# A change to a kernel

A Trainium2 kernel in Tile for eight cores. Each change is traced through the code before it is run; then its result is given, and at the end why.

## The inputs

From the reference program:

~~~python
D_MODEL = 1024
BATCH = 1
SEQ = 1024
DEPTH = 1
HEAD_DIM = 64
N_ATTN_HEADS = 8
N_KV_GROUPS = 2
HEADS_PER_GROUP = N_ATTN_HEADS // N_KV_GROUPS
ATTN_WIDTH = N_ATTN_HEADS * HEAD_DIM
CONV_WIDTH = D_MODEL - ATTN_WIDTH
KV_WIDTH = N_KV_GROUPS * HEAD_DIM
N_BRANCH = 3
CMP_BLOCK = 32
CMP_STRIDE = 16
CMP_HIDDEN = 4 * HEAD_DIM
SEL_BLOCK = 64
SEL_TOPK = 16
WINDOW = 512
Q_BLOCK = 128
CONV_K = 3
D_FF = 4 * D_MODEL
IN_WIDTH = ATTN_WIDTH + 6 * KV_WIDTH + N_BRANCH * N_ATTN_HEADS + 3 * CONV_WIDTH
EPS = 1e-6
NEG = -1e30
FORCE_BONUS = 1e4
kernel_name = "nsa_shortconv_hymba_trunk"
_drawn_inputs = setup_float32
def setup_float32(seed: int = 0) -> dict:
    key = jax.random.key(0)
    ks = jax.random.split(key, 16)
    f32 = jnp.float32
    def nrm(k, shape, scale):
        return jax.random.normal(k, shape, f32) * scale
    return {
        'x': nrm(ks[0], (BATCH, SEQ, D_MODEL), 1.0),
        'g_mix_norm': 1.0 + nrm(ks[1], (DEPTH, D_MODEL), 0.02),
        'w_in': nrm(ks[2], (DEPTH, D_MODEL, IN_WIDTH), D_MODEL ** -0.5),
        'g_q': 1.0 + nrm(ks[3], (DEPTH, HEAD_DIM), 0.02),
        'g_k': 1.0 + nrm(ks[4], (DEPTH, N_BRANCH, HEAD_DIM), 0.02),
        'pe_cmp': nrm(ks[5], (DEPTH, 2, CMP_BLOCK, HEAD_DIM), 0.1),
        'w_cmp1': nrm(ks[6], (DEPTH, 2, CMP_BLOCK * HEAD_DIM, CMP_HIDDEN), (CMP_BLOCK * HEAD_DIM) ** -0.5),
        'b_cmp1': nrm(ks[7], (DEPTH, 2, CMP_HIDDEN), 0.01),
        'w_cmp2': nrm(ks[8], (DEPTH, 2, CMP_HIDDEN, HEAD_DIM), CMP_HIDDEN ** -0.5),
        'b_cmp2': nrm(ks[9], (DEPTH, 2, HEAD_DIM), 0.01),
        'conv_w': nrm(ks[10], (DEPTH, CONV_K, CONV_WIDTH), CONV_K ** -0.5),
        'g_out': 1.0 + nrm(ks[11], (DEPTH, D_MODEL), 0.02),
        'w_o': nrm(ks[12], (DEPTH, D_MODEL, D_MODEL), (2 * DEPTH * D_MODEL) ** -0.5),
        'g_ffn_norm': 1.0 + nrm(ks[13], (DEPTH, D_MODEL), 0.02),
        'w_up': nrm(ks[14], (DEPTH, D_MODEL, D_FF), D_MODEL ** -0.5),
        'w_down': nrm(ks[15], (DEPTH, D_FF, D_MODEL), (2 * DEPTH * D_FF) ** -0.5),
    }
def setup_float32(seed=0):
    import zlib
    import numpy as np
    out = dict(_drawn_inputs(seed))
    spreads = {}
    factors = {'g_mix_norm': 2.831,
     'g_q': 8.0,
     'g_k': 8.0,
     'b_cmp1': 8.0,
     'b_cmp2': 8.0,
     'g_out': 4.544,
     'g_ffn_norm': 4.103}
    for name, (base, spread) in spreads.items():
        noise = np.random.default_rng([zlib.crc32(name.encode()), seed]).standard_normal(out[name].shape)
        drawn = base * np.exp(spread * noise) if base else spread * noise
        out[name] = __import__('jax').numpy.asarray(drawn.astype(out[name].dtype))
    for name, factor in factors.items():
        out[name] = (out[name] * factor).astype(out[name].dtype)
    return out
def setup_inputs():
    return {k: jnp.asarray(v).astype(jnp.bfloat16) for k, v in setup_float32(0).items()}
~~~

## The kernel

This version passes the check below. Parts that the changes do not touch are left out, as marked.

~~~python
import numpy as np
import ml_dtypes
import concourse.bass as bass
from concourse import mybir
from concourse.libnrt import PhysicalAddress
from concourse.replica_groups import get_dma_mask_from_physical, logical_to_physical_core_id
BF = mybir.dt.bfloat16
F16 = mybir.dt.float16
F32 = mybir.dt.float32
AF = mybir.ActivationFunctionType
ALU = mybir.AluOpType
AX = mybir.AxisListType
POOL = mybir.EngineType.Pool
NEG = -1e30
EPS = 1e-6
MS = 128.0
DBG = None
OW = (256, 256, 256, 128, 128)
PB = {"mp": 3, "sp": 2, "o": 2, "cv": 1}
def input_shard_spec():
    return {
        "w_cmp1": (None, "hbm", None, None),
        "pe_cmp": (None, "hbm", None, None),
        "b_cmp1": (None, "hbm", None),
        "w_cmp2": (None, "hbm", None, None),
        "b_cmp2": (None, "hbm", None),
        "conv_w": (None, None, "hbm"),
        "w_up": (None, None, "hbm"),
        "w_down": (None, "hbm", None),
    }
def _tables():
# ... lines 32 to 37 left out
    blk = ((k // 64) == (q // 64)).astype(np.float32)
# ... lines 39 to 41 left out
    cm = np.where((16 * n + 31 <= t) & (n < 63), 0.0, NEG).astype(ml_dtypes.bfloat16)
    aug = np.zeros((8, 7, 3136), np.float32)
# ... lines 44 to 46 left out
    for r in range(8):
# ... lines 48 to 52 left out
        for b, (lo, pos) in enumerate(((1024, tt), (2048, tt), (3072, ce))):
            w = len(pos)
            aug[r, b, lo : lo + w] = MS
# ... lines 56 to 60 left out
    return cbf, cf16, cm, aug.astype(np.float16), flag
def _phys(arm, r):
    node = int(arm) // 128
    return logical_to_physical_core_id(arm.logical - arm.logical % 8 + r, node)
def _peer(arm, r):
    p = _phys(arm, r)
    pa = PhysicalAddress.from_phys(p)
    return dict(pid=pa.pnc, routing_id=pa.rid, dma_engine_mask=get_dma_mask_from_physical(arm.pa.phys, p))
def _masks(arm, src, dests):
    m = {d: get_dma_mask_from_physical(_phys(arm, src), _phys(arm, d)) for d in dests}
    small = min(m.values(), key=lambda v: bin(v).count("1"))
    rest = {v & ~small for v in m.values()} - {0}
    if any(v != small for v in m.values()) and len(rest) == 1:
        m = {d: small if v == small else v & ~small for d, v in m.items()}
    else:
        m = {d: small for d in dests}
    return m
def _fused(cc, arm, r, moves, sem):
    masks = _masks(arm, r, {d for d, _, _ in moves})
    out = []
    for mask in sorted(set(masks.values())):
        pieces = []
        for d, dst, src in moves:
            if masks[d] == mask:
                p = _peer(arm, d)
                to = bass.Dst(dst, rid=p["routing_id"], pnc=p["pid"], write_sem=sem.sem)
                pieces.append(([bass.Src(src)], [to]))
        out.append(bass.RemoteDMATransfer(pieces=pieces, dma_engine_mask=mask))
    cc.remote_dma_fused(out)
def _fused_incs(arm, r, group):
    return sum(bin(_masks(arm, q, group)[r]).count("1") for q in group)
def _incs(arm, senders):
    return sum(bin(get_dma_mask_from_physical(_phys(arm, r), arm.pa.phys)).count("1") for r in senders)
def kernel(tc, ins, outs):
# ... lines 95 to 102 left out
    qa = pid // 2
    sh = pid % 2
    def rsqrt(eng, out, in_, scale):
        nc.scalar.activation(out, in_, AF.Ln, bias=eps_t[0 : out.shape[0], :], scale=scale)
        nc.scalar.activation(out, out, AF.Exp, scale=-0.5)
    from contextlib import ExitStack
    with ExitStack() as es:
        sb = es.enter_context(tc.sbuf_pool(name="sb", bufs=1))
        wk = es.enter_context(tc.sbuf_pool(name="wk", bufs=2))
        ps = es.enter_context(tc.psum_pool(name="ps", bufs=2))
        def T(shape, dt, name, tag=None):
            return sb.tile(shape, dt, name=name, tag=tag or name)
        def bank(name, tag, shape=(128, 512), dt=F32):
            return ps.tile(list(shape), dt, name=name, tag=tag, bufs=PB[tag])
        def dump(name, ap):
            if DBG is None:
                return
            DBG[name] = 1
            d = nc.dram_tensor("dbg_" + name, list(ap.shape), ap.dtype)
            nc.sync.dma_start(out=d.ap() if hasattr(d, "ap") else d[:], in_=ap)
        xt = T([128, 2, 1024], BF, "xt")
        xh = T([18, 1024], BF, "xh")
        xo = T([128, 1024], BF, "xo")
        wq = T([128, 8, 256], BF, "wq")
        wkk = T([128, 8, 2, 64], BF, "wkk")
        wv = T([128, 8, 140], BF, "wv")
        wc = T([128, 8, 128], BF, "wc")
        wcv = T([128, 8, 3, 256], BF, "wcv", tag="tg_wcv")
        cbf = T([128, 384], BF, "cbf")
        cf = T([128, 256], F16, "cf")
        cm = T([64, 1024], BF, "cm")
# ... lines 134 to 136 left out
        w1 = T([128, 16, 256], BF, "w1", tag="tg_w1")
        w2 = T([128, 2, 64], BF, "w2")
# ... lines 139 to 141 left out
        Qa = T([71, 1024], F16, "Qa")
        Ks = T([71, 1024], F16, "Ks")
        Kw = T([71, 1024], F16, "Kw")
        Kc = T([71, 64], F16, "Kc")
        V = T([128, 8, 2, 65], BF, "V")
        Vc = T([64, 65], BF, "Vc")
        G = T([128, 8, 3], F32, "G")
        cmp_in = T([64, 8, 16], F32, "cmp_in")
# ... lines 150 to 156 left out
        ident = cbf[:, 0:128]
        idf = cf[:, 0:128]
        blk = cf[:, 128:256]
        x_d = ins["x"][0]
        wi = ins["w_in"][0].rearrange("(k p) f -> p k f", p=128)
# ... lines 162 to 166 left out
        nc.sync.dma_start(out=xh[0:2, :], in_=x_d[bass.ds((qa * 256 + 1022) % 1024, 2), :])
        nc.sync.dma_start(out=xh[2:18, :], in_=x_d[bass.ds((qa * 256 + 256) % 1024, 16), :])
# ... lines 169 to 173 left out
        aug = d_aug[bass.ds(pid, 1)].rearrange("o p f -> (o p) f")
# ... lines 175 to 178 left out
        nc.sync.dma_start(out=wc[:], in_=wi[:, :, bass.ds(sh * 128 + 512, 128)])
        nc.sync.dma_start(out=w1[:], in_=ins["w_cmp1"][0, 0].rearrange("(i p) h -> p i h", p=128))
        nc.sync.dma_start(out=Kc[64:71, :], in_=aug[:, 3072:3136])
        nc.scalar.dma_start(out=cbf[:], in_=d_cbf[:, :])
        nc.scalar.dma_start(out=cf[:], in_=d_cf16[:, :])
        def rowA(n, src):
            k = src.shape[0]
            nc.gpsimd.dma_start(out=vecA[n : n + k, 0 : src.shape[1]], in_=src)
        def row(n, src, c0=0):
            k = src.shape[0]
            nc.gpsimd.dma_start(out=vecB[n : n + k, c0 : c0 + src.shape[1]], in_=src)
# ... lines 190 to 215 left out
        cc = es.enter_context(
            tc.collective(
                replica_groups=groups,
                shared_outs=[
                    t[:] for t in (Qa, Ks, Kw, V, G, cmp_in, cvT, at, h2p, prt, *ogs)
                ],
# ... lines 222 to 224 left out
        S_QK, S_V, S_CMP, S_CV, S_AT, S_H2 = cc.sems[:6]
        S_PR = cc.sems[7 : 7 + len(OW)]
        S_OUT = cc.sems[7 + len(OW) :]
# ... lines 228 to 230 left out
        def load_conv(src):
            nc.vector.tensor_copy(wcv[0:1, 0, :, 0:1], src.unsqueeze(1).to_broadcast([1, 3, 1]))
            for i in range(3):
                nc.sync.dma_start(out=wcv[:, :, i, :], in_=wi[:, :, bass.ds(sh * 256 + 1304 + 512 * i, 256)])
        def load_wo(src):
            nc.gpsimd.tensor_copy(wo[0:1, 0:8:4, 0:1], src.unsqueeze(1).to_broadcast([1, 2, 1]))
            nc.gpsimd.tensor_copy(wo[64:65, 0, 0:1], src)
            for s in range(2):
                nc.sync.dma_start(
                    out=wo[64 * s : 64 * s + 64, 0:4, :],
                    in_=wo_d[256 * s : 256 * s + 256, :].rearrange("(a d) f -> d a f", d=64),
                )
            nc.sync.dma_start(out=wo[:, 4:8, :], in_=wo_d[512:1024, :].rearrange("(k p) f -> p k f", p=128))
            nc.sync.dma_start(out=xo[:], in_=x_d[bass.ds(pid * 128, 128), :])
        def load_up(eng, src, i0, i1):
            eng.tensor_copy(
                wup[0:1, 0, 256 * i0 : 256 * i1 : 256], src.to_broadcast([1, i1 - i0])
            )
            for i in range(i0, i1):
                nc.sync.dma_start(out=wup[:, :, 256 * i : 256 * i + 256], in_=wu_d[:, :, 256 * i : 256 * i + 256])
        def load_down(src):
            nc.gpsimd.tensor_copy(wdn[0:1, 0:16:2, 0:1], src.unsqueeze(1).to_broadcast([1, 8, 1]))
            for i in range(8):
                nc.sync.dma_start(out=wdn[:, 2 * i : 2 * i + 2, :], in_=wd_d[:, 2 * i : 2 * i + 2, :])
# ... lines 255 to 260 left out
        ss = T([128, 3], F32, "ss")
        rs = T([128, 3], F32, "rs")
        junk = T([128, 2, 1024], BF, "junk")
        hn = T([128, 2, 1024], F16, "hn", tag="tg_hn")
        hh = T([18, 1024], F16, "hh")
        hT = T([128, 8, 274], F16, "hT")
        g_mix = vA[:, 0:8].unsqueeze(2)
        nc.scalar.activation(junk[:, 0, :], xt[:, 0, :], AF.Square, accum_out=ss[:, 0:1])
        nc.vector.scalar_tensor_tensor(
            junk[:, 1, :], xt[:, 1, :], 1.0, xt[:, 1, :], ALU.mult, ALU.mult, accum_out=ss[:, 1:2]
        )
        for t in range(2):
# ... lines 273 to 277 left out
            ts = slice(2 + 128 * t, 130 + 128 * t)
# ... lines 279 to 293 left out
        QT = T([128, 2, 256], F16, "QT")
        KT = T([128, 256], F16, "KT")
        for m in (0, 1, 2):
# ... lines 297 to 300 left out
            sq = wk.tile([128, 256], BF, name="sq")
# ... lines 302 to 304 left out
            rq = wk.tile([128, 256], F32, name="rq")
# ... lines 306 to 315 left out
        vB = T([128, 41], F32, "vB")
# ... lines 317 to 344 left out
        for arm in tc.SwitchCoreId([POOL]):
# ... lines 346 to 365 left out
            )
            cc.wait_inc(S_QK, 2 * _fused_incs(arm, r, mine), acquire=[Ks[:], Kw[:], Qa[:]])
            cc.wait_inc(S_V, _fused_incs(arm, r, mine), acquire=[V[:], G[:]])
        load_conv(KT[0:1, 0:1])
        zc = bank("zc", "mp")
        for k in range(8):
            nc.tensor.matmul(zc[:, 0:272], wc[:, k, :], hT[:, k, 2:274], start=(k == 0), stop=(k == 7))
        B = T([128, 3, 272], F16, "B")
        nc.gpsimd.memset(B[:], 0.0)
        for g in range(2):
            nc.vector.tensor_copy(B[0:64, g, :], zc[64 * g : 64 * g + 64, 0:272])
            nc.vector.tensor_copy(B[64:128, g, 0:271], zc[64 * g : 64 * g + 64, 1:272])
        nc.vector.tensor_copy(B[:, 2, 0:32].rearrange("p (i u) -> p i u", u=2)[:, :, 0], vB[:, 25:41])
        hd = bank("hd", "mp", (128, 2, 3, 16))
# ... lines 380 to 388 left out
        b1 = T([128, 2], F32, "b1")
        nc.vector.tensor_tensor(b1[:], hd[:, :, 2, 0], vB[:, 22:24], ALU.add)
        y = T([128, 2, 32], F32, "y")
        y2 = T([128, 2, 32], F32, "y2")
        gl = T([128, 2, 32], BF, "gl")
# ... lines 394 to 407 left out
        cp = bank("cp", "cv")
        for j in range(2):
            nc.tensor.matmul(cp[0:64, 0:32], w2[:, j, :], gl[:, j, :], start=(j == 0), stop=(j == 1))
        csrc = T([64, 4, 2, 16], F32, "csrc")
# ... lines 412 to 418 left out
        inc = cc.remote_dma_broadcast_einops(
            cmp_in[:],
            csrc[:].rearrange("p a g n -> p (a g) n"),
            remote_sem=S_CMP,
            rearrange="R p S f -> S p R f",
        )
        cc.wait_inc(S_CMP, inc, acquire=[cmp_in[:]])
        load_wo(cmp_in[0:1, 0, 0:1])
        load_up(nc.gpsimd, cmp_in[0:1, 0, 0:1], 0, 4)
        ci = cmp_in[:].rearrange("p (a s) n -> p a s n", s=2)
        ksq = T([64, 64], BF, "ksq")
        nc.scalar.activation(ksq[:].rearrange("p (a n) -> p a n", a=4), ci[:, :, 0, :], AF.Square)
        kcp = bank("kcp", "cv")
        nc.tensor.matmul(kcp[0:64, 0:64], blk[0:64, 0:64], ksq[:], start=True, stop=True)
        kcr = T([64, 64], F32, "kcr")
        rsqrt(None, kcr[:], kcp[0:64, 0:64], 1.0 / 64)
        gk0 = T([64, 1], F32, "gk0")
# ... lines 436 to 444 left out
        vcb = T([64, 64], BF, "vcb")
        nc.vector.tensor_copy(vcb[:].rearrange("p (a n) -> p a n", a=4), ci[:, :, 1, :])
        vcp = bank("vcp", "cv", (128, 1024), BF)
# ... lines 448 to 456 left out
        M_c = cbf[:, 128:256]
        M_f = cbf[:, 256:384]
        osb = T([128, 8, 64], BF, "osb")
        def qk(out, i, kt, s0, s1, win, first=True):
            n = 128 * (s1 - s0)
            masks = []
            if s1 == i + 1:
                masks.append((n - 128, M_c))
            if win and i >= 4 and s0 == i - 4:
                masks.append((0, M_f))
            nc.tensor.matmul(
                out[:, 0:n], Qa[:, 128 * i : 128 * i + 128], kt[:, 128 * s0 : 128 * s1], start=first, stop=not masks
            )
            for mi, (c0, mk) in enumerate(masks):
                nc.tensor.matmul(out[:, c0 : c0 + 128], mk, ident, start=False, stop=(mi == len(masks) - 1))
        def max_pass(c, tiles):
            st = T([128, 2, 3, 2], F32, f"st{c}")
            nc.vector.memset(st[:], -3e38)
            for ti, i in enumerate(tiles):
                n = i + 1
                if n <= 2:
                    mp = bank("mp", "mp")
                    for b, kt in enumerate((Ks, Kw)):
                        qk(mp[:, 128 * n * b : 128 * n * (b + 1)], i, kt, 0, n, b == 1)
                    nc.vector.tensor_reduce(
                        st[:, ti, 0:2, 0],
                        mp[:, 0 : 256 * n].rearrange("p (b k) -> p b k", b=2),
                        axis=AX.X,
                        op=ALU.max,
                    )
                    continue
                for b, (kt, lo) in enumerate(((Ks, 0), (Kw, max(0, i - 4)))):
                    cuts = list(range(lo, n, 4))
                    for si, s0 in enumerate(cuts):
                        s1 = min(n, s0 + 4)
                        mp = bank("mp", "mp")
                        qk(mp, i, kt, s0, s1, b == 1)
                        nc.vector.tensor_reduce(
                            st[:, ti, b, si : si + 1], mp[:, 0 : 128 * (s1 - s0)], axis=AX.X, op=ALU.max
                        )
            t0 = tiles[0]
            mc = bank("mc", "mp", (128, 2, 64))
            for ti, i in enumerate(tiles):
                nc.tensor.matmul(mc[:, ti, :], Qa[:, 128 * i : 128 * i + 128], Kc[:], start=True, stop=False)
                nc.tensor.matmul(
                    mc[:, ti, :], cm[:, 128 * i : 128 * i + 128], ident[0:64, 0:64], start=False, stop=True
                )
            nc.vector.tensor_reduce(st[:, :, 2, 0:1], mc[:], axis=AX.X, op=ALU.max)
            nc.vector.tensor_scalar(st[:, :, 2, 0:1], st[:, :, 2, 0:1], -8e6, None, ALU.max)
            mx = T([128, 2, 3], F32, f"mx{c}")
            nc.vector.tensor_tensor(mx[:].unsqueeze(3), st[:, :, :, 0:1], st[:, :, :, 1:2], ALU.max)
            mh = T([128, 2, 3], F16, f"mh{c}")
            nc.vector.tensor_scalar(mh[:], mx[:], -1.0 / MS, None, ALU.mult)
            mt = bank("mt", "mp")
            for ti in range(2):
                nc.tensor.matmul(mt[64:67, 128 * ti : 128 * ti + 128], mh[:, ti, :], idf, start=True, stop=True)
            nc.scalar.activation(Qa[64:67, 128 * t0 : 128 * t0 + 256], mt[64:67, 0:256], AF.Copy)
        def exp_pass(c, tiles):
            t0, t1 = tiles[0], tiles[1]
            q0c = 128 * t0
            o = bank("o", "o", (128, 3, 2, 65))
            segs = [(0, 0, t0, t1 + 1)]
            for b in (2, 1):
                for kb in range(max(0, t0 - 4) if b == 2 else 0, t1 + 1):
                    segs.append((b, kb, max(kb, t0), (min(kb + 5, t1 + 1) if b == 2 else t1 + 1)))
            groups_ = []
            for sg in segs:
                n = 128 * (sg[3] - sg[2])
                if not groups_ or groups_[-1][0] + n > 512 or groups_[-1][1][-1][0] == 0:
                    groups_.append([0, []])
                groups_[-1][1].append(sg)
                groups_[-1][0] += n
            first = True
            for gi, (tot, gs) in enumerate(groups_):
                sp = bank("sp", "sp")
                P = wk.tile([128, 512], BF, name="P", bufs=4)
                c0 = 0
                for si, (b, kb, i0, i1) in enumerate(gs):
                    n = 128 * (i1 - i0)
                    if b == 0:
                        nc.tensor.matmul(sp[0:64, 0:n], Kc[:], Qa[:, 128 * i0 : 128 * i1], start=True, stop=False)
                        nc.tensor.matmul(
                            sp[0:64, 0:n], ident[0:64, 0:64], cm[:, 128 * i0 : 128 * i1], start=False, stop=True
                        )
                    else:
                        kt = Kw if b == 2 else Ks
                        masks = []
                        if i0 == kb:
                            masks.append((0, M_c))
                        if b == 2 and i1 == kb + 5:
                            masks.append((n - 128, M_f))
                        nc.tensor.matmul(
                            sp[:, c0 : c0 + n],
                            kt[:, 128 * kb : 128 * kb + 128],
                            Qa[:, 128 * i0 : 128 * i1],
                            start=True,
                            stop=not masks,
                        )
                        for mi, (m0, mk) in enumerate(masks):
                            nc.tensor.matmul(
                                sp[:, c0 + m0 : c0 + m0 + 128], ident, mk, start=False, stop=(mi == len(masks) - 1)
                            )
                    c0 += n
                np_ = 64 if gs[0][0] == 0 else 128
                nc.scalar.activation(P[0:np_, 0:tot], sp[0:np_, 0:tot], AF.Exp)
                c0 = 0
                for si, (b, kb, i0, i1) in enumerate(gs):
                    for i in range(i0, i1):
                        last = gi == len(groups_) - 1 and si == len(gs) - 1 and i == i1 - 1
                        rhs = Vc[:] if b == 0 else V[:, kb, 2 - b if b == 2 else 0, :]
                        if b == 2:
                            rhs = V[:, kb, 1, :]
                        nc.tensor.matmul(
                            o[:, b, i - t0, :],
                            P[0:np_, c0 + 128 * (i - i0) : c0 + 128 * (i - i0) + 128],
                            rhs,
                            start=first,
                            stop=last,
                        )
                        first = False
                    c0 += 128 * (i1 - i0)
            rc = T([128, 3, 2], F32, f"rc{c}")
            nc.vector.tensor_scalar(rc[:].unsqueeze(3), o[:, :, :, 64:65], 1e-30, None, ALU.max)
            nc.vector.reciprocal(rc[:], rc[:])
            nc.vector.tensor_tensor(rc[:], rc[:], G[:, t0 : t0 + 2, :].rearrange("p t b -> p b t"), ALU.mult)
            acc = wk.tile([128, 3, 2, 64], F32, name="acc")
            nc.vector.tensor_tensor(
                acc[:], o[:, :, :, 0:64], rc[:].unsqueeze(3).to_broadcast([128, 3, 2, 64]), ALU.mult
            )
            nc.vector.tensor_tensor(acc[:, 0], acc[:, 0], acc[:, 1], ALU.add)
            nc.vector.tensor_tensor(osb[:, t0 : t0 + 2, :], acc[:, 0], acc[:, 2], ALU.add)
        CH = [(6, 7), (4, 5), (2, 3), (0, 1)]
        max_pass(0, CH[0])
        max_pass(1, CH[1])
        exp_pass(0, CH[0])
        cvs = T([128, 2, 2, 128], BF, "cvs")
        for j in range(2):
            zs = []
            for i in range(3):
                z = bank("zcv", "cv")
                for k in range(8):
                    nc.tensor.matmul(
                        z[:, 0:258], wcv[:, k, i, 128 * j : 128 * j + 128], hT[:, k, 0:258], start=(k == 0), stop=(k == 7)
                    )
                zt = wk.tile([128, 258], F32, name=f"zt{i}", bufs=1)
                nc.scalar.activation(zt[:], z[:, 0:258], AF.Copy)
                zs.append(zt)
            zh, zg, zb = zs
            nc.gpsimd.tensor_tensor(zh[:], zg[:], zh[:], ALU.mult)
            ws = []
            for t in range(3):
                wt = wk.tile([128, 256], F32, name=f"cw{t}", bufs=1)
                nc.scalar.activation(
                    wt[:], zh[:, t : t + 256], AF.Copy, scale=vB[:, 16 + 2 * t + j : 17 + 2 * t + j]
                )
                ws.append(wt)
            v0 = ws[0]
            nc.gpsimd.tensor_tensor(v0[:], v0[:], ws[1][:], ALU.add)
            nc.gpsimd.tensor_tensor(v0[:], v0[:], ws[2][:], ALU.add)
            nc.gpsimd.tensor_tensor(
                cvs[:, :, j, :],
                zb[:, 2:258].rearrange("p (s t) -> p s t", s=2),
                v0[:].rearrange("p (s t) -> p s t", s=2),
                ALU.mult,
            )
        dump("cvs", cvs[:])
        for arm in tc.SwitchCoreId([POOL]):
            r = arm.logical % 8
            s = r % 2
            for j in (s, 1 - s):
                cc.remote_dma(cvT[:, 2 * s : 2 * s + 2, :], cvs[:, j], remote_sem=S_CV, **_peer(arm, r - s + j))
            cc.wait_inc(S_CV, _incs(arm, [r, r ^ 1]), acquire=[cvT[:]])
        max_pass(2, CH[2])
        exp_pass(1, CH[1])
        max_pass(3, CH[3])
        exp_pass(2, CH[2])
        exp_pass(3, CH[3])
        dump("osb", osb[:])
        inc = cc.remote_dma_broadcast_einops(
            at[:], osb[:], remote_sem=S_AT, rearrange="R p S f -> S p R f"
        )
        cc.wait_inc(S_AT, inc, acquire=[at[:]])
        load_up(nc.gpsimd, at[0:1, 0, 0:1], 4, 8)
        csq = T([128, 4, 128], BF, "csq")
# ... lines 641 to 676 left out
        xf = T([128, 1024], F32, "xf", tag="tg_xf")
# ... lines 678 to 703 left out
        for side, src in enumerate((h2, h2p)):
            aa = actb[:, side]
            actT.append(aa)
            for f4 in range(4):
# ... lines 708 to 718 left out
                rl = wk.tile([128, 4, 128], BF, name="rl")
                nc.scalar.activation(rl[:], up[:], AF.Relu)
                nc.vector.tensor_tensor(aa[:, 4 * f4 : 4 * f4 + 4, :], rl[:], rl[:], ALU.mult)
        NC_ = len(OW)
        offs = [sum(OW[:i]) for i in range(NC_)]
        def down_pair(i):
            cs = slice(offs[i], offs[i] + OW[i])
            dn = bank("dn", "sp")
            for k in range(16):
                nc.tensor.matmul(dn[:, 0 : OW[i]], actT[1][:, k, :], wdn[:, k, cs], start=(k == 0), stop=(k == 15))
            nc.scalar.activation(psrc[:, cs], dn[:, 0 : OW[i]], AF.Copy)
            for arm in tc.SwitchCoreId([POOL]):
                r = arm.logical % 8
                cc.remote_dma(prt[:, cs], psrc[:, cs], remote_sem=S_PR[i], **_peer(arm, r ^ 1))
                cc.wait_inc(S_PR[i], _incs(arm, [r ^ 1]), acquire=[prt[:, cs]])
# ... lines 734 to 755 left out
~~~

## The check

Each version is built for the chip and then run in the instruction-level simulator with its race detector on. The run must end, and the outputs must be finite and agree with the reference within bounds. A version can fail by a data race, a semaphore race, a deadlock, NaN or inf, wrong values, a read of memory that it has not written, or a refusal by the build. The simulator fills memory that was never written with NaN and refuses most reads of bytes that still belong to an earlier tile. Tile gives a tile its slot at its first write; tiles of one tag take their slots in the order in which the code first writes them, while other ready work may be reordered; a deadlock over slots is found when the kernel is built. The race detector takes semaphore waits and drains, with what follows from them, as order. Queue order serves between TensorE's matmuls and transposes, except in the row-tile case below; on another engine it does not order a compute instruction's write after an earlier compute instruction's read, whatever the distance. It also counts as data races, when nothing orders them, two engines on one PSUM bank and 32-partition quadrant, reads included; two matmuls from different row tiles of one tiling mode into one bank and quadrant; and two Pool instructions in which different Q7 cores both read or both write the same 16 partitions, the cores being counted from each operand's start partition. A wait on an engine's compute instruction covers its earlier compute instructions. Most reads of SBUF or PSUM bytes last written under another tensor's name are refused, padding included.

## Change 1, to the kernel above

~~~diff
--- before.py
+++ after.py
@@ -52,7 +52,8 @@
         aug[r, 6, :1024] = -sl * (tt % 128)
         for b, (lo, pos) in enumerate(((1024, tt), (2048, tt), (3072, ce))):
             w = len(pos)
-            aug[r, b, lo : lo + w] = MS
+            if b < 2:
+                aug[r, b, lo : lo + w] = MS
             aug[r, 3, lo : lo + w] = sl * 128 * (pos // 128)
             aug[r, 4, lo : lo + w] = sl * (pos % 128)
             aug[r, 5:7, lo : lo + w] = 1.0
@@ -164,20 +165,20 @@
         for t in range(2):
             nc.sync.dma_start(out=xt[:, t, :], in_=x_d[bass.ds(qa * 256 + 128 * t, 128), :])
         nc.sync.dma_start(out=wq[:], in_=wi[:, :, bass.ds(sh * 256, 256)])
-        nc.sync.dma_start(out=xh[0:2, :], in_=x_d[bass.ds((qa * 256 + 1022) % 1024, 2), :])
-        nc.sync.dma_start(out=xh[2:18, :], in_=x_d[bass.ds((qa * 256 + 256) % 1024, 16), :])
         for i, t in ((0, wkk), (1, wv)):
             for j in range(2):
                 dst = wkk[:, :, j, :] if i == 0 else wv[:, :, 64 * j : 64 * j + 64]
                 nc.sync.dma_start(out=dst, in_=wi[:, :, bass.ds(sh * 64 + 768 + 128 * (i + 2 * j), 64)])
         nc.sync.dma_start(out=wv[:, :, 128:140], in_=wi[:, :, bass.ds(sh * 12 + 1280, 12)])
+        nc.sync.dma_start(out=xh[0:2, :], in_=x_d[bass.ds((qa * 256 + 1022) % 1024, 2), :])
+        nc.sync.dma_start(out=xh[2:18, :], in_=x_d[bass.ds((qa * 256 + 256) % 1024, 16), :])
         aug = d_aug[bass.ds(pid, 1)].rearrange("o p f -> (o p) f")
         nc.sync.dma_start(out=Ks[64:71, :], in_=aug[:, 1024:2048])
         nc.sync.dma_start(out=Qa[64:71, :], in_=aug[:, 0:1024])
         nc.sync.dma_start(out=Kw[64:71, :], in_=aug[:, 2048:3072])
         nc.sync.dma_start(out=flag[:], in_=d_flag[bass.ds(pid, 1)].rearrange("o p f -> (o p) f"))
-        nc.sync.dma_start(out=wc[:], in_=wi[:, :, bass.ds(sh * 128 + 512, 128)])
-        nc.sync.dma_start(out=w1[:], in_=ins["w_cmp1"][0, 0].rearrange("(i p) h -> p i h", p=128))
+        for i in range(3):
+            nc.sync.dma_start(out=wcv[:, :, i, :], in_=wi[:, :, bass.ds(sh * 256 + 1304 + 512 * i, 256)])
         nc.sync.dma_start(out=Kc[64:71, :], in_=aug[:, 3072:3136])
         nc.scalar.dma_start(out=cbf[:], in_=d_cbf[:, :])
         nc.scalar.dma_start(out=cf[:], in_=d_cf16[:, :])
@@ -228,10 +229,11 @@
         wo_d = ins["w_o"][0]
         wu_d = ins["w_up"][0].rearrange("(k p) f -> p k f", p=128)
         wd_d = ins["w_down"][0].rearrange("(k p) f -> p k f", p=128)
-        def load_conv(src):
-            nc.vector.tensor_copy(wcv[0:1, 0, :, 0:1], src.unsqueeze(1).to_broadcast([1, 3, 1]))
-            for i in range(3):
-                nc.sync.dma_start(out=wcv[:, :, i, :], in_=wi[:, :, bass.ds(sh * 256 + 1304 + 512 * i, 256)])
+        def load_cmp(src):
+            nc.vector.tensor_copy(wc[0:1, 0, 0:1], src)
+            nc.vector.tensor_copy(w1[0:1, 0, 0:1], src)
+            nc.sync.dma_start(out=wc[:], in_=wi[:, :, bass.ds(sh * 128 + 512, 128)])
+            nc.sync.dma_start(out=w1[:], in_=ins["w_cmp1"][0, 0].rearrange("(i p) h -> p i h", p=128))
         def load_wo(src):
             nc.gpsimd.tensor_copy(wo[0:1, 0:8:4, 0:1], src.unsqueeze(1).to_broadcast([1, 2, 1]))
             nc.gpsimd.tensor_copy(wo[64:65, 0, 0:1], src)
@@ -258,7 +260,7 @@
         nc.vector.tensor_copy(vA[:], vps[:, 0:10])
         gq8 = T([128, 1], F32, "gq8")
         nc.vector.tensor_scalar(gq8[:], vA[:, 8:9], 0.125, None, ALU.mult)
-        ss = T([128, 3], F32, "ss")
+        ss = T([128, 4], F32, "ss")
         rs = T([128, 3], F32, "rs")
         junk = T([128, 2, 1024], BF, "junk")
         hn = T([128, 2, 1024], F16, "hn", tag="tg_hn")
@@ -266,15 +268,20 @@
         hT = T([128, 8, 274], F16, "hT")
         g_mix = vA[:, 0:8].unsqueeze(2)
         nc.scalar.activation(junk[:, 0, :], xt[:, 0, :], AF.Square, accum_out=ss[:, 0:1])
+        nc.scalar.activation(junk[:, 1, 0:512], xt[:, 1, 0:512], AF.Square, accum_out=ss[:, 1:2])
         nc.vector.scalar_tensor_tensor(
-            junk[:, 1, :], xt[:, 1, :], 1.0, xt[:, 1, :], ALU.mult, ALU.mult, accum_out=ss[:, 1:2]
-        )
+            junk[:, 1, 512:1024], xt[:, 1, 512:1024], 1.0, xt[:, 1, 512:1024], ALU.mult, ALU.mult, accum_out=ss[:, 3:4]
+        )
+        nc.vector.tensor_tensor(ss[:, 1:2], ss[:, 1:2], ss[:, 3:4], ALU.add)
         for t in range(2):
             rsqrt(None, rs[:, t : t + 1], ss[:, t : t + 1], 1.0 / 1024)
             nc.vector.tensor_scalar(hn[:, t, :], xt[:, t, :], rs[:, t : t + 1], None, ALU.mult)
             tp = bank(f"tp{t}", "mp", (128, 8, 128), F16)
             for k in range(8):
                 nc.tensor.transpose(tp[:, k, :], hn[:, t, 128 * k : 128 * k + 128], idf)
+            wb = bank("wb", "sp")
+            for i in range(5):
+                nc.tensor.matmul(wb[:], idf, hn[:, t, 0:512], start=True, stop=True)
             ts = slice(2 + 128 * t, 130 + 128 * t)
             nc.vector.tensor_tensor(
                 hT[:, 0:5, ts], tp[:, 0:5, :], g_mix[:, 0:5].to_broadcast([128, 5, 128]), ALU.mult
@@ -366,94 +373,7 @@
             )
             cc.wait_inc(S_QK, 2 * _fused_incs(arm, r, mine), acquire=[Ks[:], Kw[:], Qa[:]])
             cc.wait_inc(S_V, _fused_incs(arm, r, mine), acquire=[V[:], G[:]])
-        load_conv(KT[0:1, 0:1])
-        zc = bank("zc", "mp")
-        for k in range(8):
-            nc.tensor.matmul(zc[:, 0:272], wc[:, k, :], hT[:, k, 2:274], start=(k == 0), stop=(k == 7))
-        B = T([128, 3, 272], F16, "B")
-        nc.gpsimd.memset(B[:], 0.0)
-        for g in range(2):
-            nc.vector.tensor_copy(B[0:64, g, :], zc[64 * g : 64 * g + 64, 0:272])
-            nc.vector.tensor_copy(B[64:128, g, 0:271], zc[64 * g : 64 * g + 64, 1:272])
-        nc.vector.tensor_copy(B[:, 2, 0:32].rearrange("p (i u) -> p i u", u=2)[:, :, 0], vB[:, 25:41])
-        hd = bank("hd", "mp", (128, 2, 3, 16))
-        for j in range(2):
-            for i in range(16):
-                nc.tensor.matmul(
-                    hd[:, j],
-                    w1[:, i, 128 * j : 128 * j + 128],
-                    B[:, :, 2 * i : 2 * i + 241 : 16],
-                    start=(i == 0),
-                    stop=(i == 15),
-                )
-        b1 = T([128, 2], F32, "b1")
-        nc.vector.tensor_tensor(b1[:], hd[:, :, 2, 0], vB[:, 22:24], ALU.add)
-        y = T([128, 2, 32], F32, "y")
-        y2 = T([128, 2, 32], F32, "y2")
-        gl = T([128, 2, 32], BF, "gl")
-        nc.vector.tensor_tensor(
-            y[:],
-            hd[:, :, 0:2, :].rearrange("p j g n -> p j (g n)"),
-            b1[:].unsqueeze(2).to_broadcast([128, 2, 32]),
-            ALU.add,
-        )
-        nc.vector.tensor_tensor(y2[:], y[:], y[:], ALU.mult)
-        nc.vector.tensor_scalar(y2[:], y2[:], 0.044715, 1.0, ALU.mult, ALU.add)
-        nc.vector.tensor_tensor(y2[:], y2[:], y[:], ALU.mult)
-        nc.vector.tensor_scalar(y2[:], y2[:], -1.5957691216057308, 80.0, ALU.mult, ALU.min)
-        nc.scalar.activation(y2[:], y2[:], AF.Exp)
-        nc.vector.tensor_scalar(y2[:], y2[:], 1.0, None, ALU.add)
-        nc.vector.reciprocal(y2[:], y2[:])
-        nc.vector.tensor_tensor(gl[:], y[:], y2[:], ALU.mult)
-        cp = bank("cp", "cv")
-        for j in range(2):
-            nc.tensor.matmul(cp[0:64, 0:32], w2[:, j, :], gl[:, j, :], start=(j == 0), stop=(j == 1))
-        csrc = T([64, 4, 2, 16], F32, "csrc")
-        nc.vector.tensor_scalar(
-            csrc[:],
-            cp[0:64, 0:32].rearrange("p (g n) -> p g n", g=2).unsqueeze(1).to_broadcast([64, 4, 2, 16]),
-            vB[0:64, 24:25],
-            None,
-            ALU.add,
-        )
-        inc = cc.remote_dma_broadcast_einops(
-            cmp_in[:],
-            csrc[:].rearrange("p a g n -> p (a g) n"),
-            remote_sem=S_CMP,
-            rearrange="R p S f -> S p R f",
-        )
-        cc.wait_inc(S_CMP, inc, acquire=[cmp_in[:]])
-        load_wo(cmp_in[0:1, 0, 0:1])
-        load_up(nc.gpsimd, cmp_in[0:1, 0, 0:1], 0, 4)
-        ci = cmp_in[:].rearrange("p (a s) n -> p a s n", s=2)
-        ksq = T([64, 64], BF, "ksq")
-        nc.scalar.activation(ksq[:].rearrange("p (a n) -> p a n", a=4), ci[:, :, 0, :], AF.Square)
-        kcp = bank("kcp", "cv")
-        nc.tensor.matmul(kcp[0:64, 0:64], blk[0:64, 0:64], ksq[:], start=True, stop=True)
-        kcr = T([64, 64], F32, "kcr")
-        rsqrt(None, kcr[:], kcp[0:64, 0:64], 1.0 / 64)
-        gk0 = T([64, 1], F32, "gk0")
-        nc.vector.tensor_copy(gk0[:], vB[64:128, 24:25])
-        nc.vector.scalar_tensor_tensor(
-            Kc[0:64, :].rearrange("p (a n) -> p a n", a=4),
-            ci[:, :, 0, :],
-            gk0[:],
-            kcr[:].rearrange("p (a n) -> p a n", a=4),
-            ALU.mult,
-            ALU.mult,
-        )
-        vcb = T([64, 64], BF, "vcb")
-        nc.vector.tensor_copy(vcb[:].rearrange("p (a n) -> p a n", a=4), ci[:, :, 1, :])
-        vcp = bank("vcp", "cv", (128, 1024), BF)
-        nc.tensor.transpose(vcp[0:64, 0:64], vcb[:], ident[0:64, 0:64])
-        nc.vector.memset(Vc[:, 64:65], 1.0)
-        nc.vector.tensor_copy(Vc[:, 0:64], vcp[0:64, 0:64])
-        dump("Kc", Kc[0:64, :])
-        dump("Vc", Vc[:])
-        dump("Qa", Qa[0:64, :])
-        dump("Ks", Ks[0:64, :])
-        dump("V", V[:])
-        dump("G", G[:])
+        load_cmp(KT[0:1, 0:1])
         M_c = cbf[:, 128:256]
         M_f = cbf[:, 256:384]
         osb = T([128, 8, 64], BF, "osb")
@@ -470,7 +390,7 @@
             for mi, (c0, mk) in enumerate(masks):
                 nc.tensor.matmul(out[:, c0 : c0 + 128], mk, ident, start=False, stop=(mi == len(masks) - 1))
         def max_pass(c, tiles):
-            st = T([128, 2, 3, 2], F32, f"st{c}")
+            st = T([128, 2, 2, 2], F32, f"st{c}")
             nc.vector.memset(st[:], -3e38)
             for ti, i in enumerate(tiles):
                 n = i + 1
@@ -495,34 +415,69 @@
                             st[:, ti, b, si : si + 1], mp[:, 0 : 128 * (s1 - s0)], axis=AX.X, op=ALU.max
                         )
             t0 = tiles[0]
-            mc = bank("mc", "mp", (128, 2, 64))
-            for ti, i in enumerate(tiles):
-                nc.tensor.matmul(mc[:, ti, :], Qa[:, 128 * i : 128 * i + 128], Kc[:], start=True, stop=False)
-                nc.tensor.matmul(
-                    mc[:, ti, :], cm[:, 128 * i : 128 * i + 128], ident[0:64, 0:64], start=False, stop=True
-                )
-            nc.vector.tensor_reduce(st[:, :, 2, 0:1], mc[:], axis=AX.X, op=ALU.max)
-            nc.vector.tensor_scalar(st[:, :, 2, 0:1], st[:, :, 2, 0:1], -8e6, None, ALU.max)
-            mx = T([128, 2, 3], F32, f"mx{c}")
+            mx = T([128, 2, 2], F32, f"mx{c}")
             nc.vector.tensor_tensor(mx[:].unsqueeze(3), st[:, :, :, 0:1], st[:, :, :, 1:2], ALU.max)
             mh = T([128, 2, 3], F16, f"mh{c}")
-            nc.vector.tensor_scalar(mh[:], mx[:], -1.0 / MS, None, ALU.mult)
+            nc.gpsimd.memset(mh[:], 0.0)
+            nc.vector.tensor_scalar(mh[:, :, 0:2], mx[:], -1.0 / MS, None, ALU.mult)
             mt = bank("mt", "mp")
             for ti in range(2):
                 nc.tensor.matmul(mt[64:67, 128 * ti : 128 * ti + 128], mh[:, ti, :], idf, start=True, stop=True)
             nc.scalar.activation(Qa[64:67, 128 * t0 : 128 * t0 + 256], mt[64:67, 0:256], AF.Copy)
+        ac = T([128, 8, 64], F32, "ac", tag="wkk")
+        def cmp_pass():
+            mc = bank("mc", "mp", (128, 8, 64))
+            for i in range(8):
+                nc.tensor.matmul(mc[:, i, :], Qa[:, 128 * i : 128 * i + 128], Kc[:], start=True, stop=False)
+                nc.tensor.matmul(
+                    mc[:, i, :], cm[:, 128 * i : 128 * i + 128], ident[0:64, 0:64], start=False, stop=True
+                )
+            sc = T([128, 8], F32, "sc")
+            nc.vector.tensor_reduce(sc[:], mc[:], axis=AX.X, op=ALU.max)
+            mhc = T([128, 8], F16, "mhc")
+            nc.vector.tensor_scalar(mhc[:], sc[:], -8e6, -1.0 / MS, ALU.max, ALU.mult)
+            msr = T([1, 64], F16, "msr")
+            nc.vector.memset(msr[:], MS)
+            Qm = T([1, 1024], F16, "Qm", tag="xh")
+            for h in range(2):
+                mt = bank("mt2", "mp")
+                for i in range(4):
+                    nc.tensor.matmul(
+                        mt[0:1, 128 * i : 128 * i + 128], mhc[:, 4 * h + i : 4 * h + i + 1], idf, start=True, stop=True
+                    )
+                hs = slice(512 * h, 512 * h + 512)
+                nc.scalar.activation(Qm[:, hs], mt[0:1, :], AF.Copy)
+                sp = bank("sp", "sp")
+                nc.tensor.matmul(sp[0:64, :], Kc[:], Qa[:, hs], start=True, stop=False)
+                nc.tensor.matmul(sp[0:64, :], ident[0:64, 0:64], cm[:, hs], start=False, stop=False)
+                nc.tensor.matmul(sp[0:64, :], msr[:], Qm[:, hs], start=False, stop=True)
+                P = wk.tile([128, 512], BF, name="P", bufs=4)
+                nc.scalar.activation(P[0:64, :], sp[0:64, :], AF.Exp)
+                o = bank("oc", "cv", (128, 4, 65))
+                for i in range(4):
+                    nc.tensor.matmul(o[:, i, :], P[0:64, 128 * i : 128 * i + 128], Vc[:], start=True, stop=True)
+                rc = T([128, 4], F32, f"rcc{h}")
+                nc.vector.tensor_scalar(rc[:].unsqueeze(2), o[:, :, 64:65], 1e-30, None, ALU.max)
+                nc.vector.reciprocal(rc[:], rc[:])
+                nc.vector.tensor_tensor(rc[:], rc[:], G[:, 4 * h : 4 * h + 4, 0], ALU.mult)
+                nc.vector.tensor_tensor(
+                    ac[:, 4 * h : 4 * h + 4, :],
+                    o[:, :, 0:64],
+                    rc[:].unsqueeze(2).to_broadcast([128, 4, 64]),
+                    ALU.mult,
+                )
         def exp_pass(c, tiles):
             t0, t1 = tiles[0], tiles[1]
             q0c = 128 * t0
-            o = bank("o", "o", (128, 3, 2, 65))
-            segs = [(0, 0, t0, t1 + 1)]
-            for b in (2, 1):
-                for kb in range(max(0, t0 - 4) if b == 2 else 0, t1 + 1):
-                    segs.append((b, kb, max(kb, t0), (min(kb + 5, t1 + 1) if b == 2 else t1 + 1)))
+            o = bank("o", "o", (128, 2, 2, 65))
+            segs = []
+            for b in (1, 0):
+                for kb in range(max(0, t0 - 4) if b else 0, t1 + 1):
+                    segs.append((b, kb, max(kb, t0), (min(kb + 5, t1 + 1) if b else t1 + 1)))
             groups_ = []
             for sg in segs:
                 n = 128 * (sg[3] - sg[2])
-                if not groups_ or groups_[-1][0] + n > 512 or groups_[-1][1][-1][0] == 0:
+                if not groups_ or groups_[-1][0] + n > 512:
                     groups_.append([0, []])
                 groups_[-1][1].append(sg)
                 groups_[-1][0] += n
@@ -533,67 +488,55 @@
                 c0 = 0
                 for si, (b, kb, i0, i1) in enumerate(gs):
                     n = 128 * (i1 - i0)
-                    if b == 0:
-                        nc.tensor.matmul(sp[0:64, 0:n], Kc[:], Qa[:, 128 * i0 : 128 * i1], start=True, stop=False)
+                    kt = (Ks, Kw)[b]
+                    masks = []
+                    if i0 == kb:
+                        masks.append((0, M_c))
+                    if b == 1 and i1 == kb + 5:
+                        masks.append((n - 128, M_f))
+                    nc.tensor.matmul(
+                        sp[:, c0 : c0 + n],
+                        kt[:, 128 * kb : 128 * kb + 128],
+                        Qa[:, 128 * i0 : 128 * i1],
+                        start=True,
+                        stop=not masks,
+                    )
+                    for mi, (m0, mk) in enumerate(masks):
                         nc.tensor.matmul(
-                            sp[0:64, 0:n], ident[0:64, 0:64], cm[:, 128 * i0 : 128 * i1], start=False, stop=True
+                            sp[:, c0 + m0 : c0 + m0 + 128], ident, mk, start=False, stop=(mi == len(masks) - 1)
                         )
-                    else:
-                        kt = Kw if b == 2 else Ks
-                        masks = []
-                        if i0 == kb:
-                            masks.append((0, M_c))
-                        if b == 2 and i1 == kb + 5:
-                            masks.append((n - 128, M_f))
-                        nc.tensor.matmul(
-                            sp[:, c0 : c0 + n],
-                            kt[:, 128 * kb : 128 * kb + 128],
-                            Qa[:, 128 * i0 : 128 * i1],
-                            start=True,
-                            stop=not masks,
-                        )
-                        for mi, (m0, mk) in enumerate(masks):
-                            nc.tensor.matmul(
-                                sp[:, c0 + m0 : c0 + m0 + 128], ident, mk, start=False, stop=(mi == len(masks) - 1)
-                            )
                     c0 += n
-                np_ = 64 if gs[0][0] == 0 else 128
-                nc.scalar.activation(P[0:np_, 0:tot], sp[0:np_, 0:tot], AF.Exp)
+                nc.scalar.activation(P[:, 0:tot], sp[:, 0:tot], AF.Exp)
                 c0 = 0
                 for si, (b, kb, i0, i1) in enumerate(gs):
                     for i in range(i0, i1):
-                        last = gi == len(groups_) - 1 and si == len(gs) - 1 and i == i1 - 1
-                        rhs = Vc[:] if b == 0 else V[:, kb, 2 - b if b == 2 else 0, :]
-                        if b == 2:
-                            rhs = V[:, kb, 1, :]
                         nc.tensor.matmul(
                             o[:, b, i - t0, :],
-                            P[0:np_, c0 + 128 * (i - i0) : c0 + 128 * (i - i0) + 128],
-                            rhs,
+                            P[:, c0 + 128 * (i - i0) : c0 + 128 * (i - i0) + 128],
+                            V[:, kb, b, :],
                             start=first,
-                            stop=last,
+                            stop=(gi == len(groups_) - 1 and si == len(gs) - 1 and i == i1 - 1),
                         )
                         first = False
                     c0 += 128 * (i1 - i0)
-            rc = T([128, 3, 2], F32, f"rc{c}")
+            rc = T([128, 2, 2], F32, f"rc{c}")
             nc.vector.tensor_scalar(rc[:].unsqueeze(3), o[:, :, :, 64:65], 1e-30, None, ALU.max)
             nc.vector.reciprocal(rc[:], rc[:])
-            nc.vector.tensor_tensor(rc[:], rc[:], G[:, t0 : t0 + 2, :].rearrange("p t b -> p b t"), ALU.mult)
-            acc = wk.tile([128, 3, 2, 64], F32, name="acc")
+            nc.vector.tensor_tensor(rc[:], rc[:], G[:, t0 : t0 + 2, 1:3].rearrange("p t b -> p b t"), ALU.mult)
+            acc = wk.tile([128, 2, 2, 64], F32, name="acc")
             nc.vector.tensor_tensor(
-                acc[:], o[:, :, :, 0:64], rc[:].unsqueeze(3).to_broadcast([128, 3, 2, 64]), ALU.mult
-            )
-            nc.vector.tensor_tensor(acc[:, 0], acc[:, 0], acc[:, 1], ALU.add)
-            nc.vector.tensor_tensor(osb[:, t0 : t0 + 2, :], acc[:, 0], acc[:, 2], ALU.add)
+                acc[:], o[:, :, :, 0:64], rc[:].unsqueeze(3).to_broadcast([128, 2, 2, 64]), ALU.mult
+            )
+            nc.vector.tensor_tensor(acc[:, 0], acc[:, 0], ac[:, t0 : t0 + 2, :], ALU.add)
+            nc.vector.tensor_tensor(osb[:, t0 : t0 + 2, :], acc[:, 0], acc[:, 1], ALU.add)
         CH = [(6, 7), (4, 5), (2, 3), (0, 1)]
         max_pass(0, CH[0])
         max_pass(1, CH[1])
-        exp_pass(0, CH[0])
         cvs = T([128, 2, 2, 128], BF, "cvs")
         for j in range(2):
             zs = []
             for i in range(3):
-                z = bank("zcv", "cv")
+                z = bank("zcv", "o")
                 for k in range(8):
                     nc.tensor.matmul(
                         z[:, 0:258], wcv[:, k, i, 128 * j : 128 * j + 128], hT[:, k, 0:258], start=(k == 0), stop=(k == 7)
@@ -626,7 +569,96 @@
             for j in (s, 1 - s):
                 cc.remote_dma(cvT[:, 2 * s : 2 * s + 2, :], cvs[:, j], remote_sem=S_CV, **_peer(arm, r - s + j))
             cc.wait_inc(S_CV, _incs(arm, [r, r ^ 1]), acquire=[cvT[:]])
+        zc = bank("zc", "sp")
+        for k in range(8):
+            nc.tensor.matmul(zc[:, 0:272], wc[:, k, :], hT[:, k, 2:274], start=(k == 0), stop=(k == 7))
+        B = T([128, 3, 272], F16, "B")
+        nc.gpsimd.memset(B[:], 0.0)
+        for g in range(2):
+            nc.scalar.activation(B[0:64, g, :], zc[64 * g : 64 * g + 64, 0:272], AF.Copy)
+            nc.scalar.activation(B[64:128, g, 0:271], zc[64 * g : 64 * g + 64, 1:272], AF.Copy)
+        nc.vector.tensor_copy(B[:, 2, 0:32].rearrange("p (i u) -> p i u", u=2)[:, :, 0], vB[:, 25:41])
+        hd = bank("hd", "sp", (128, 2, 3, 16))
+        for j in range(2):
+            for i in range(16):
+                nc.tensor.matmul(
+                    hd[:, j],
+                    w1[:, i, 128 * j : 128 * j + 128],
+                    B[:, :, 2 * i : 2 * i + 241 : 16],
+                    start=(i == 0),
+                    stop=(i == 15),
+                )
+        b1 = T([128, 2], F32, "b1")
+        nc.vector.tensor_tensor(b1[:], hd[:, :, 2, 0], vB[:, 22:24], ALU.add)
+        y = T([128, 2, 32], F32, "y")
+        y2 = T([128, 2, 32], F32, "y2")
+        gl = T([128, 2, 32], BF, "gl")
+        nc.vector.tensor_tensor(
+            y[:],
+            hd[:, :, 0:2, :].rearrange("p j g n -> p j (g n)"),
+            b1[:].unsqueeze(2).to_broadcast([128, 2, 32]),
+            ALU.add,
+        )
+        nc.vector.tensor_tensor(y2[:], y[:], y[:], ALU.mult)
+        nc.vector.tensor_scalar(y2[:], y2[:], 0.044715, 1.0, ALU.mult, ALU.add)
+        nc.vector.tensor_tensor(y2[:], y2[:], y[:], ALU.mult)
+        nc.vector.tensor_scalar(y2[:], y2[:], -1.5957691216057308, 80.0, ALU.mult, ALU.min)
+        nc.scalar.activation(y2[:], y2[:], AF.Exp)
+        nc.vector.tensor_scalar(y2[:], y2[:], 1.0, None, ALU.add)
+        nc.vector.reciprocal(y2[:], y2[:])
+        nc.vector.tensor_tensor(gl[:], y[:], y2[:], ALU.mult)
+        cp = bank("cp", "cv")
+        for j in range(2):
+            nc.tensor.matmul(cp[0:64, 0:32], w2[:, j, :], gl[:, j, :], start=(j == 0), stop=(j == 1))
+        csrc = T([64, 4, 2, 16], F32, "csrc")
+        nc.vector.tensor_scalar(
+            csrc[:],
+            cp[0:64, 0:32].rearrange("p (g n) -> p g n", g=2).unsqueeze(1).to_broadcast([64, 4, 2, 16]),
+            vB[0:64, 24:25],
+            None,
+            ALU.add,
+        )
+        inc = cc.remote_dma_broadcast_einops(
+            cmp_in[:],
+            csrc[:].rearrange("p a g n -> p (a g) n"),
+            remote_sem=S_CMP,
+            rearrange="R p S f -> S p R f",
+        )
+        cc.wait_inc(S_CMP, inc, acquire=[cmp_in[:]])
+        load_wo(cmp_in[0:1, 0, 0:1])
+        load_up(nc.gpsimd, cmp_in[0:1, 0, 0:1], 0, 4)
+        ci = cmp_in[:].rearrange("p (a s) n -> p a s n", s=2)
+        ksq = T([64, 64], BF, "ksq")
+        nc.scalar.activation(ksq[:].rearrange("p (a n) -> p a n", a=4), ci[:, :, 0, :], AF.Square)
+        kcp = bank("kcp", "cv")
+        nc.tensor.matmul(kcp[0:64, 0:64], blk[0:64, 0:64], ksq[:], start=True, stop=True)
+        kcr = T([64, 64], F32, "kcr")
+        rsqrt(None, kcr[:], kcp[0:64, 0:64], 1.0 / 64)
+        gk0 = T([64, 1], F32, "gk0")
+        nc.vector.tensor_copy(gk0[:], vB[64:128, 24:25])
+        nc.vector.scalar_tensor_tensor(
+            Kc[0:64, :].rearrange("p (a n) -> p a n", a=4),
+            ci[:, :, 0, :],
+            gk0[:],
+            kcr[:].rearrange("p (a n) -> p a n", a=4),
+            ALU.mult,
+            ALU.mult,
+        )
+        vcb = T([64, 64], BF, "vcb")
+        nc.vector.tensor_copy(vcb[:].rearrange("p (a n) -> p a n", a=4), ci[:, :, 1, :])
+        vcp = bank("vcp", "cv", (128, 1024), BF)
+        nc.tensor.transpose(vcp[0:64, 0:64], vcb[:], ident[0:64, 0:64])
+        nc.vector.memset(Vc[:, 64:65], 1.0)
+        nc.vector.tensor_copy(Vc[:, 0:64], vcp[0:64, 0:64])
+        dump("Kc", Kc[0:64, :])
+        dump("Vc", Vc[:])
+        dump("Qa", Qa[0:64, :])
+        dump("Ks", Ks[0:64, :])
+        dump("V", V[:])
+        dump("G", G[:])
+        exp_pass(0, CH[0])
         max_pass(2, CH[2])
+        cmp_pass()
         exp_pass(1, CH[1])
         max_pass(3, CH[3])
         exp_pass(2, CH[2])
@@ -674,7 +706,7 @@
         x2b, psrc = xps[:, 0], xps[:, 1]
         h2 = T([128, 8, 128], BF, "h2")
         hp = bank("hp", "mp", (128, 8, 128), BF)
-        xf = T([128, 1024], F32, "xf", tag="tg_xf")
+        xf = T([128, 1024], F32, "xf", tag="wq")
         for h in range(2):
             pa = bank(f"pa{h}", "o")
             for c in range(2):
~~~

### Trace

1. The hunks, in the diff's order.
 - `_tables`: `aug` row 2 over 3072.. no longer receives MS, so `Kc[66]` is 0.
 - Loads: the `xh` loads move after `wv`; `wcv` is loaded up front; the `wc` and `w1` loads leave this place.
 - `load_conv` becomes `load_cmp` (writes `wc` and `w1`).
 - Norm: `ss` widens to 4 columns; the second square is split between ScalarE and VectorE; five `wb` matmuls are added (tag "sp").
 - The compression block moves from before the attention passes to after the conv exchange. `zc` and `hd` go to tag "sp", and the copies into `B` go to ScalarE.
 - `max_pass`: branch 2 is dropped, and `mh[:, :, 2]` is set by a memset.
 - New `ac` (tag "wkk") and `cmp_pass` with `mc`, `sc`, `mhc`, `msr`, `Qm` (tag "xh"), `mt2`, `oc`, `rcc0/1`.
 - `exp_pass`: two branches, plus a read of `ac`.
 - Order of calls: `exp_pass(0)` moves after the compression block, and `cmp_pass()` stands after `max_pass(2)`. `zcv` moves to tag "o", and `xf` takes tag "wq".

2. Table and `Kc`. For b=2, `lo`=3072; rows 3 to 6 are still set, row 2 keeps the zeros of `np.zeros`. `Kc[64:71]` is loaded from it, so rows 64 to 66 of `Kc` are 0 and whatever stands in `Qa[64:67]` contributes 0 if it is finite. Those `Qa` rows are loaded from `aug[:, 0:1024]` and later overwritten by `max_pass`. In `cmp_pass` the tiles 0 and 1 still carry the table's values, which are finite. The stabiliser now comes from `msr` times `Qm`: 128 × (−max/128). That matches the dropped row's purpose.

3. Loads. Does `xh` still precede its readers? The halo readers come after all loads in code, so tile tracking makes them wait. `wcv` loads now have no priming copy and are the first accesses of that tile; the conv matmuls read `wcv` afterwards. `wc` and `w1` are primed by VectorE writes from `KT[0:1, 0:1]`, then the DMAs overwrite them whole, a tracked write after write. Which other tiles carry "tg_wcv" and "tg_w1" is in left-out lines; no verdict rests on it.

4. Norm. `ss[:, 1:2]` is written by ScalarE, `ss[:, 3:4]` by VectorE, and the add reads both before `rsqrt`. The accumulations cover 0:512 and 512:1024, together the 1024 that the factor 1/1024 expects. `wb` is [128,512] fp32, one bank of 2048 bytes; each of its five matmuls has `start=True`, with F16 operands on both sides, and nobody reads it. It holds an "sp" slot only until its last matmul. This closes.

5. Tags and sizes. `ac` has 8·64·4 = 2048 bytes per partition, `wkk` 8·2·64·2 = 2048. `Qm` has 1024·2 = 2048, `xh` 2048. `xf` has 4096, `wq` 8·256·2 = 4096. PSUM tags total 3+2+2+1 = 8 banks as before. `mc` is 8·64·4 = 2048 bytes, exactly a bank; `oc` is 4·65·4 = 1040; `o` is 2·2·65·4 = 1040. None passes a bank.

6. Accumulation in the new banks. In `mc`, does the `start=True` of i=1 harm i=0? The Trainium skill's page on PSUM states that such a matmul clears the written bits of its whole 2 KiB bank over the quadrants written, not the data. Group i=0 is already complete (`stop=True`) when i=1 starts, and TensorE matmuls run in order, so its data stands. The same holds for `oc` (one matmul per group) and `mt2`. In `sp[0:64]` the three matmuls form one group with `start` on the first only, all from row 0.

7. `exp_pass` in two branches. With b in (1, 0): `kt = (Ks, Kw)[b]` and `V[:, kb, b, :]`. The old code used V index 1 for the window and 0 for the selected branch, so they match. The `o` bank starts once, with `first`, and later columns find clear bits and overwrite. For the pass with tiles (6,7), window keys run from 2 to 7, selected keys from 0 to 7. `G[:, t0:t0+2, 1:3]` lines up with b=0 selected and b=1 window; `cmp_pass` uses `G[..., 0]`. Values agree with the old formula.

8. Who writes `ac`, and when? The only writes are in `cmp_pass`: `ac[:, 4 * h : 4 * h + 4, :]`, for h=0 columns 0 to 3 and for h=1 columns 4 to 7. The only reads are in `exp_pass`: `nc.vector.tensor_tensor(acc[:, 0], acc[:, 0], ac[:, t0 : t0 + 2, :], ALU.add)`.
 The calls in code order: `max_pass(0)`, `max_pass(1)`, conv and its exchange, the compression block, `exp_pass(0, CH[0])`, `max_pass(2, CH[2])`, `cmp_pass()`, `exp_pass(1, CH[1])`, `max_pass(3)`, `exp_pass(2)`, `exp_pass(3)`.
 First trip: `exp_pass(0)` has `t0` = 6 and reads `ac[:, 6:8, :]`. At that point no instruction has written `ac`; columns 6 and 7 come only from the h=1 trip of `cmp_pass`, two calls later. Middle trip: `exp_pass(1)` reads `ac[:, 4:6]` after `cmp_pass`, sound. Last trip: `exp_pass(3)` reads `ac[:, 0:2]`, sound.

9. Could reordering by the scheduler rescue the first trip? Dependencies are recorded as instructions are traced, so the add in `exp_pass(0)` is an earlier reader and the multiply in `cmp_pass` a later writer. That gives a write-after-read edge: the writer waits for the reader, never the reverse. No legal schedule gives the add the compressed branch's values.

10. What does the read meet? `ac` gets its slot at its first write, which lies behind the reader, so the reader names a tile without written bytes. The "wkk" slot holds `wkk`'s bf16 weights, written under another tensor's name, and such a read is refused. Could the missing slot instead appear as a build-time deadlock? If the scheduler made the reader wait for a slot granted by the writer that waits on the reader, it would; no printed line decides that. The underlying event is a read before any write.

11. Remaining places. `mh`: the GpSimd memset precedes the VectorE write of columns 0:2 on the same tile, a tracked order, and SBUF is legal for GpSimd. `B`: ScalarE reads `zc` in PSUM and writes SBUF, legal. `Qm[:, hs]` is written by ScalarE before the matmul that reads it. `sc` is written whole by the reduce over 64 columns. `cmp_in` waits move with their block; `S_CMP` and `S_CV` keep one wait each on their own semaphores.

12. Weighing. Step 8 is certain on every schedule: `exp_pass(0)` adds `ac[:, 6:8, :]` before `cmp_pass` has written anything there. No other place shows a fault. The forecast is a failure as a read of a tile not yet written; a deadlock over the slot is the next likeliest form, a refusal by the build the one after.

Verdict before the run: it reads memory that it has not written, or goes out of bounds (chance of passing: 3 in 100).

### Result

The version read memory that it had not written, or went out of bounds.

~~~text
concourse.bass_interp.WorkerFailure: Worker process crashed during simulation: 1 (exit code 1), 2 (exit code 1), 3 (exit code 1), 4 (exit code 1), 5 (exit code 1), 6 (exit code 1), 7 (exit code 1), 8 (exit code 1)
Worker 1 raised RuntimeError: Attempt to read data for sbuf tensor ac_2926 (id: 66) accessed memory that's potentially conflicting with
- wkk_110 (line 115, id: 10)
(The other workers' errors are in this exception's `raised`, and on stderr.)
~~~

## Trying a fix

Steps 8 to 10 found this: the message's `ac_2926` is the tile that `exp_pass(0, CH[0])` reads before `cmp_pass()` writes it, and `wkk_110` is the earlier tile whose bytes still hold its slot. The first read of `ac` has to follow `cmp_pass()`.

~~~diff
--- before.py
+++ after.py
@@ -657,7 +657,7 @@
         dump("V", V[:])
         dump("G", G[:])
-        exp_pass(0, CH[0])
         max_pass(2, CH[2])
         cmp_pass()
+        exp_pass(0, CH[0])
         exp_pass(1, CH[1])
         max_pass(3, CH[3])
~~~

Both trips of `cmp_pass` now write all eight columns of `ac` before any `exp_pass` adds them, and `Qa`'s columns for tiles 6 and 7 stay unchanged meanwhile. Bank counts and SBUF sizes do not change. The remaining risk is a hidden fault: the reused slots of `xh` and `wq`, or the Pool memsets of `mh` near the one-partition copy to `wo[64:65]`, on different Q7 cores. These weigh less than the closed fault. Chance of passing: 82 in 100.

The patched version passed the check.

The run confirms that the traced order was the fault; the patched version was not run on a chip. The patch cures it: the add for tiles 6 and 7 now reads what `cmp_pass` wrote. It gives up the change's placing of `exp_pass(0)` ahead of `max_pass(2)` and `cmp_pass()`, although only the add of `ac` needs the later place. The change's other hunks were tested only together.

## Why change 1 failed

The deciding rule, that most reads of SBUF or PSUM bytes last written under another tensor's name are refused, comes from the check's description. Before the change no `ac` existed: the compression block preceded every pass, and the compressed branch was summed inside `exp_pass`.

A chip's result would be wrong too (not run): by the code, tiles 6 and 7 would get stale bytes, likely weights read as fp32, in place of the compressed branch in `osb`.

The trace in hindsight. Step 8 decided it, step 9 ruled out a rescue by reordering, and step 10 named the refusal over `wkk`'s bytes.

The recounted sizes hold: `ac` and `wkk` 2048 bytes each, `Qm` and `xh` 2048, `xf` and `wq` 4096, `mc` 2048, `oc` and `o` 1040, PSUM 8 banks. Step 1 is too broad in saying that the copies into `B` go to ScalarE, since the copy from `vB[:, 25:41]` stays on VectorE. Its "five `wb` matmuls" are five in each of the two trips over `t`, ten in all.

The result settles step 10's doubt: the build finished and the simulator refused the read, so no slot deadlock came first. Step 3 left the carriers of "tg_wcv" and "tg_w1" open as unseen lines; the pass of the patched version shows no fault there. The trace named no second fault, and the run showed none.

To carry over. When a term of a sum is moved into its own pass with its own tile, list the calls in code order and check that each slice of that tile is written before the first call that reads it, especially where the tile reuses another's tag.
